# Re-slotting the gated-attention pipeline: decay tiles, query state and the meta-token state spread over numbered slots

A Trainium2 kernel in Tile, reviewed for correctness before it was run.

## The reference

~~~python
import jax
import jax.numpy as jnp
from jax import lax
import numpy as np
D_MODEL = 1024
BATCH = 1
SEQ = 1024
DEPTH = 1
N_META = 16
GLA_WIDTH = D_MODEL // 2
GLA_HEADS = 4
GLA_DV = GLA_WIDTH // GLA_HEADS
GLA_DK = GLA_DV // 2
GLA_QK = GLA_HEADS * GLA_DK
GATE_RANK = 16
GATE_NORM = 16.0
CHUNK = 64
SUB = 16
CONV_CH = D_MODEL - GLA_WIDTH
CONV_K = 3
D_FF = 4 * D_MODEL
EPS = 1e-6
PROJ_SIZES = (GLA_QK, GLA_QK, GLA_WIDTH, GLA_WIDTH, GATE_RANK, CONV_CH, CONV_CH, CONV_CH)
PROJ_WIDTH = 2 * GLA_QK + 2 * GLA_WIDTH + GATE_RANK + 3 * CONV_CH
kernel_name = "hymba_gla_shortconv_block"
def rms_norm(x, w):
    xf = x.astype(jnp.float32)
    y = xf * lax.rsqrt(jnp.mean(xf * xf, axis=-1, keepdims=True) + EPS)
    return (y * w.astype(jnp.float32)).astype(x.dtype)
def split_cols(p):
    outs = []
    start = 0
    for s in PROJ_SIZES:
        outs.append(p[..., start:start + s])
        start += s
    return outs
def gla_chunked(q, k, v, gk):
    Bsz, Lp, H, dk = q.shape
    dv = v.shape[-1]
    N = Lp // CHUNK
    S = CHUNK // SUB
    def blk(t):
        return t.reshape(Bsz, N, S, SUB, H, t.shape[-1]).transpose(0, 4, 1, 2, 3, 5)
    q, k, v, gk = blk(q), blk(k), blk(v), blk(gk)
    b = jnp.cumsum(gk.reshape(Bsz, H, N, CHUNK, dk), axis=3).reshape(Bsz, H, N, S, SUB, dk)
    b_end = b[..., -1, :]
    r = jnp.concatenate([jnp.zeros_like(b_end[:, :, :, :1]), b_end[:, :, :, :-1]], axis=3)
    q_r = q * jnp.exp(b - r[..., None, :])
    lower = jnp.arange(S)[:, None] > jnp.arange(S)[None, :]
    expo = r[:, :, :, :, None, None, :] - b[:, :, :, None, :, :, :]
    expo = jnp.where(lower[:, :, None, None], expo, -jnp.inf)
    k_rel = k[:, :, :, None] * jnp.exp(expo)
    a_off = jnp.einsum('bhnsid,bhnstjd->bhnsitj', q_r, k_rel)
    causal = jnp.tril(jnp.ones((SUB, SUB), dtype=bool))
    pair = b[..., :, None, :] - b[..., None, :, :]
    pair = jnp.where(causal[:, :, None], pair, -jnp.inf)
    a_diag = jnp.einsum('bhnsid,bhnsjd,bhnsijd->bhnsij', q, k, jnp.exp(pair))
    eye = jnp.eye(S, dtype=a_off.dtype)
    a = a_off + a_diag[..., None, :] * eye[:, None, :, None]
    a = a.reshape(Bsz, H, N, CHUNK, CHUNK)
    qc = q.reshape(Bsz, H, N, CHUNK, dk)
    kc = k.reshape(Bsz, H, N, CHUNK, dk)
    vc = v.reshape(Bsz, H, N, CHUNK, dv)
    bc = b.reshape(Bsz, H, N, CHUNK, dk)
    o_intra = jnp.einsum('bhnij,bhnjv->bhniv', a, vc)
    b_last = bc[..., -1, :]
    kv = jnp.einsum('bhncd,bhncv->bhndv', kc * jnp.exp(b_last[..., None, :] - bc), vc)
    def step(h, inp):
        decay, kv_n = inp
        return h * decay[..., None] + kv_n, h
    h0 = jnp.zeros((Bsz, H, dk, dv), dtype=q.dtype)
    _, h_prev = lax.scan(step, h0, (jnp.moveaxis(jnp.exp(b_last), 2, 0), jnp.moveaxis(kv, 2, 0)))
    h_prev = jnp.moveaxis(h_prev, 0, 2)
    o_inter = jnp.einsum('bhncd,bhndv->bhncv', qc * jnp.exp(bc), h_prev)
    o = o_intra + o_inter
    return o.transpose(0, 2, 3, 1, 4).reshape(Bsz, Lp, H, dv)
def gla_branch(q, k, v, g, gr, w_gate_up, b_gate, norm_w):
    Bsz, L, _ = q.shape
    f32 = jnp.float32
    qh = q.astype(f32).reshape(Bsz, L, GLA_HEADS, GLA_DK) * (GLA_DK ** -0.5)
    kh = k.astype(f32).reshape(Bsz, L, GLA_HEADS, GLA_DK)
    vh = v.astype(f32).reshape(Bsz, L, GLA_HEADS, GLA_DV)
    gk = jax.nn.log_sigmoid(gr.astype(f32) @ w_gate_up.astype(f32) + b_gate.astype(f32)) / GATE_NORM
    gk = gk.reshape(Bsz, L, GLA_HEADS, GLA_DK)
    front = (-N_META) % CHUNK
    back = (-(front + L)) % CHUNK
    def padf(t):
        return jnp.pad(t, ((0, 0), (front, back), (0, 0), (0, 0)))
    o = gla_chunked(padf(qh), padf(kh), padf(vh), padf(gk))[:, front:front + L]
    o = rms_norm(o, norm_w)
    o = o.reshape(Bsz, L, GLA_WIDTH) * jax.nn.silu(g.astype(f32))
    return o.astype(q.dtype)
def short_conv_branch(cb, cc, cx, conv_w):
    u = cc * cx
    y = lax.conv_general_dilated(
        u, conv_w[:, None, :].astype(u.dtype), window_strides=(1,),
        padding=[(CONV_K - 1, 0)], dimension_numbers=('NWC', 'WIO', 'NWC'),
        feature_group_count=CONV_CH)
    return cb * y
def setup_inputs(seed: int = 0) -> dict:
    key = jax.random.key(seed)
    ks = jax.random.split(key, 14)
    n = jax.random.normal
    return {
        'x': n(ks[0], (BATCH, SEQ, D_MODEL), jnp.float32),
        'meta_tokens': n(ks[1], (N_META, D_MODEL), jnp.float32),
        'norm_mix_w': 1.0 + 0.01 * n(ks[2], (DEPTH, D_MODEL), jnp.float32),
        'w_in': n(ks[3], (DEPTH, D_MODEL, PROJ_WIDTH), jnp.float32) * D_MODEL ** -0.5,
        'w_gate_up': n(ks[4], (DEPTH, GATE_RANK, GLA_QK), jnp.float32) * GATE_RANK ** -0.5,
        'b_gate': 0.1 * n(ks[5], (DEPTH, GLA_QK), jnp.float32),
        'gla_norm_w': 1.0 + 0.01 * n(ks[6], (DEPTH, GLA_DV), jnp.float32),
        'conv_w': n(ks[7], (DEPTH, CONV_K, CONV_CH), jnp.float32) * CONV_K ** -0.5,
        'w_out': n(ks[8], (DEPTH, D_MODEL, D_MODEL), jnp.float32) * D_MODEL ** -0.5,
        'norm_mlp_w': 1.0 + 0.01 * n(ks[9], (DEPTH, D_MODEL), jnp.float32),
        'w_up': n(ks[10], (DEPTH, D_MODEL, D_FF), jnp.float32) * D_MODEL ** -0.5,
        'w_down': n(ks[11], (DEPTH, D_FF, D_MODEL), jnp.float32) * D_FF ** -0.5,
        'norm_final_w': 1.0 + 0.01 * n(ks[12], (D_MODEL,), jnp.float32),
    }
def reference(x, meta_tokens, norm_mix_w, w_in, w_gate_up, b_gate, gla_norm_w, conv_w,
              w_out, norm_mlp_w, w_up, w_down, norm_final_w):
    Bsz = x.shape[0]
    meta = jnp.broadcast_to(meta_tokens.astype(x.dtype)[None], (Bsz, N_META, D_MODEL))
    h = jnp.concatenate([meta, x], axis=1)
    for layer in range(DEPTH):
        hn = rms_norm(h, norm_mix_w[layer])
        proj = hn @ w_in[layer]
        q, k, v, g, gr, cb, cc, cx = split_cols(proj)
        y_gla = gla_branch(q, k, v, g, gr, w_gate_up[layer], b_gate[layer], gla_norm_w[layer])
        y_conv = short_conv_branch(cb, cc, cx, conv_w[layer]).astype(h.dtype)
        mixed = jnp.concatenate([y_gla.astype(h.dtype), y_conv], axis=-1) @ w_out[layer]
        h = h + mixed
        hn = rms_norm(h, norm_mlp_w[layer])
        h = h + jnp.square(jax.nn.relu(hn @ w_up[layer])) @ w_down[layer]
    out = rms_norm(h, norm_final_w)
    return out[:, N_META:]
_first_inputs = setup_inputs
def setup_inputs(seed=0):
    import zlib
    import numpy as np
    out = dict(_first_inputs(seed))
    spreads = {}
    factors = {'norm_mix_w': 4.48,
     'b_gate': 3.429,
     'gla_norm_w': 8.0,
     'norm_mlp_w': 7.164,
     'norm_final_w': 5.758}
    for name, (base, spread) in spreads.items():
        noise = np.random.default_rng([zlib.crc32(name.encode()), seed]).standard_normal(out[name].shape)
        drawn = base * np.exp(spread * noise) if base else spread * noise
        out[name] = jnp.asarray(drawn.astype(out[name].dtype))
    for name, factor in factors.items():
        out[name] = (out[name] * factor).astype(out[name].dtype)
    return out
_narrow_inputs = setup_inputs
def setup_inputs(seed=0):
    out = dict(_narrow_inputs(seed))
    wider = {'norm_mix_w': 3.26, 'gla_norm_w': 12.0, 'norm_mlp_w': 7.97, 'norm_final_w': 6.48}
    for name, times in wider.items():
        mean = out[name].mean()
        out[name] = (mean + times * (out[name] - mean)).astype(out[name].dtype)
    return out
_drawn_inputs = setup_inputs
def setup_inputs(seed=0):
    import zlib
    import numpy as np
    out = dict(_drawn_inputs(seed))
    spreads = {}
    factors = {}
    for name, (base, spread) in spreads.items():
        noise = np.random.default_rng([zlib.crc32(name.encode()), seed]).standard_normal(out[name].shape)
        drawn = base * np.exp(spread * noise) if base else spread * noise
        out[name] = jnp.asarray(drawn.astype(out[name].dtype))
    for name, factor in factors.items():
        out[name] = (out[name] * factor).astype(out[name].dtype)
    return out
~~~

## The kernel before

This version deadlocked:

~~~text
DeadlockException: Deadlock detected!
Tile wh_cx100_2053 (needed by I-2055, InstTensorCopy from kernel.py::60) is waiting for a slot of tag 'whi' of pool 'wp' (bufs=8); all of that tag's slots are held by wh_cb000_1463, wh_cb001_1467, wh_cb010_1473, wh_cb011_1477, wh_cc100_1779, wh_cc101_1783, wh_cc110_1789, wh_cc111_1793.
Tile wr_cb11_2378 (needed by I-2379, InstDMACopy from kernel.py::110) is waiting for a slot of tag 'raw' of pool 'wp' (bufs=3); all of that tag's slots are held by wr_cb10_2368, wr_cx10_2051, wr_cx11_2061.
Tile d32_1_1824 (needed by I-1825, InstTensorTensor from kernel.py::29) is waiting for a slot of tag 'd' of pool 'ga' (bufs=3); all of that tag's slots are held by d64_1_1773, kd_1_1767, qk_1_1771.
Tile y01h_2950 (needed by I-2956, InstTensorCopy from kernel.py::71) is waiting for a slot of tag 's1h' of pool 'units' (bufs=1); all of that tag's slots are held by hn01h_131.
If the tiles on a line above must be live at the same time, raise bufs= for their tag or give some of them another tag.
  line 1006, in kernel: with tile.TileContext(nc) as tc:
~~~

Parts that the change does not touch are left out, as marked.

~~~python
from contextlib import ExitStack, contextmanager
import concourse.bass as bass
import concourse.tile as tile
from concourse import mybir
from concourse.masks import make_identity
from concourse._compat import with_exitstack
F32 = mybir.dt.float32
F32R = mybir.dt.float32r
BF16 = mybir.dt.bfloat16
I32 = mybir.dt.int32
AF = mybir.ActivationFunctionType
ALU = mybir.AluOpType
PSUM = bass.MemoryType.PSUM
P = 128
D = 1024
T = 1024
NMETA = 16
KT = D // P
HALF = 512
DFF = 4096
EPS = 1e-6
CQ, CK, CV, CG, CR, CB, CC, CX = 0, 256, 512, 1024, 1536, 1552, 2064, 2576
LEVELS = [64, 32, 16, 8, 4, 2, 1]
@with_exitstack
def block_kernel(ctx: ExitStack, tc, x, meta, nmix, w_in, wgu, bgate, gnorm, conv_w,
# ... lines 26 to 31 left out
    const = ctx.enter_context(tc.tile_pool(name="const", bufs=1))
    units = ctx.enter_context(tc.tile_pool(name="units", bufs=1))
    wp = ctx.enter_context(tc.tile_pool(name="wp", bufs=8))
    dram = ctx.enter_context(tc.tile_pool(name="dram", bufs=1, space=bass.MemoryType.DRAM))
    nc.scalar.preload_act_table_set("natural_log_exp_and_others")
    ident = const.tile([P, P], F32, name="ident")
    make_identity(nc, ident)
    ones = const.tile([P, P], F32, name="ones")
    nc.vector.memset(ones, 1.0)
    onesv = const.tile([P, P], F32R, name="onesv")
    nc.vector.memset(onesv.bitcast(F32), 1.0 / 128.0)
    epst = const.tile([P, 1], F32, name="epst")
    nc.vector.memset(epst, EPS)
    mhalf = const.tile([P, 1], F32, name="mhalf")
    nc.vector.memset(mhalf, -0.5)
    mone = const.tile([P, 1], F32, name="mone")
    nc.vector.memset(mone, -1.0)
    rs2 = const.tile([P, 8], F32, name="rs2")
    pools = [units]
    def slot(i, part, nm, n=HALF):
        return pools[i // 4].tile([P, 4, n], F32R, tag=f"s{i}{part}", name=f"{nm}{part}")
    def unit(i, nm, n=HALF):
        return slot(i, "h", nm, n), slot(i, "l", nm, n)
    def pair(nm, shape):
        return (wp.tile(shape, F32R, tag="whi", name=f"wh_{nm}"), wp.tile(shape, F32R, tag="wlo", name=f"wl_{nm}"))
    def raw_tile(shape, nm):
        return wp.tile(shape, F32, tag="raw", name=f"wr_{nm}", bufs=3)
# ... lines 59 to 62 left out
    def rstd_of(pool, xt, junk, n, nm):
        ssq = pool.tile([P, 1], F32, tag="ssq", name=f"ssq_{nm}", bufs=3)
        rs = pool.tile([P, 1], F32, tag="rs", name=f"rs_{nm}", bufs=3)
# ... lines 66 to 72 left out
    def queue_after(later, earlier):
        tc.add_manual_dep(later.ins, earlier.ins.name,
# ... lines 75 to 78 left out
    def ordered():
        n = len(nc.cur_bb.bb.instructions)
        yield
        for i in nc.cur_bb.bb.instructions[n:]:
            prev = queue_last.get(i.engine)
            if prev is not None:
                tc.add_manual_dep(i, prev, mybir.DependencyInfo(mybir.DependencyClass.NoSync, mybir.DependencyReason.DATA),
                                  reason="queue order")
            queue_last[i.engine] = i.name
    def load_bc(pool, row, nm):
        t = pool.tile([P, D], F32, tag="wbc", name=nm)
        nc.sync.dma_start(t, row.broadcast_to([P, D]))
        return t
    def load_rows(w, c0, nm):
        out_ = []
        for a in range(4):
            raw = raw_tile([P, 2, HALF], f"{nm}{a}")
            nc.sync.dma_start(raw, w[a * 256:(a + 1) * 256, c0:c0 + HALF].rearrange("(a p) m -> p a m", p=P))
            for b in range(2):
                hl = pair(f"{nm}{a}{b}", [P, HALF])
                split(raw[:, b, :], hl)
                out_.append(hl)
        return out_
    with ExitStack() as p1:
        pm = p1.enter_context(tc.tile_pool(name="pm1", bufs=3, space=PSUM))
        pg = p1.enter_context(tc.tile_pool(name="pg1", bufs=1, space=PSUM))
        gp = p1.enter_context(tc.tile_pool(name="gp", bufs=1))
        def load_cols(w, c0, nm):
            out_ = []
            for a in range(2):
                raw = raw_tile([P, 4, 256], f"{nm}{a}")
                nc.sync.dma_start(raw, w[a * 512:(a + 1) * 512, c0:c0 + 256].rearrange("(a p) m -> p a m", p=P))
                for b in range(2):
                    hl = pair(f"{nm}{a}{b}", [P, 2, 256])
                    split(raw[:, 2 * b:2 * b + 2, :], hl)
                    out_.append(hl)
            return out_
        vo = p1.enter_context(tc.tile_pool(name="vo", bufs=8))
        vm = gp.tile([P, HALF], F32, name="vm")
        def meta_rows(ps, w):
            for k in range(KT):
                xm = hnm[:, k * 32:k * 32 + P]
                nc.tensor.matmul(ps, xm, w[k][0], start=(k == 0), stop=False)
                nc.tensor.matmul(ps, xm, w[k][1], start=False, stop=(k == KT - 1))
        hn = [[None, None], [None, None]]
        OFF = (NMETA, 0)
        NP = (HALF + NMETA) // 2
        hnm = gp.tile([P, KT * 32 + 96], F32R, name="hnm")
        v = []
        with tc.tile_pool(name="st", bufs=2) as st:
            xts, xss = {}, {}
            def load_x(t):
                n = NMETA if t == "m" else P
                xts[t] = st.tile([P, D], F32, tag="xt", name=f"xt_{t}", bufs=3)
                nc.sync.dma_start(xts[t][:n], meta if t == "m" else x[t * P:(t + 1) * P, :])
            def norm(t, act=None, dve=None):
                n = NMETA if t == "m" else P
                xt = xts.pop(t)
                xs = st.tile([P, D], F32, tag="xs", name=f"xs_{t}")
                rs = rstd_of(st, xt[:n], xs[:n], n, f"a{t}")
                if act is not None:
                    queue_after(last_sq[0], act)
                for i in range(2):
                    c = slice(i * HALF, (i + 1) * HALF)
                    last_xs[0] = nc.vector.scalar_tensor_tensor(xs[:n, c], xt[:n, c], rs[:n], wbc[:n, c],
                                                                op0=ALU.mult, op1=ALU.mult)
# ... lines 145 to 147 left out
            def transposes(t):
                xs = xss.pop(t)
                if t == "m":
                    pt = pm.tile([P, KT, NMETA], F32, tag="pm", name="ptm")
                    for k in range(KT):
                        nc.tensor.transpose(pt[:, k, :], xs[:NMETA, k * P:(k + 1) * P], ident[:NMETA, :NMETA])
                    nc.vector.memset(hnm[:, KT * 32:].bitcast(F32), 0.0)
                    hv = hnm[:, 0:KT * 32].rearrange("p (k m) -> p k m", m=32)
                    split_evac(pt, hv[:, :, 0:16], hv[:, :, 16:32])
                    for g in range(2):
                        uh, ul = hn[0][g]
                        split_evac(pt[:, 4 * g:4 * g + 4, :], uh[:, :, 0:NMETA], ul[:, :, 0:NMETA])
                    return
                h, o = divmod(t, 4)
                for g in range(2):
# ... lines 163 to 165 left out
                    pt = pm.tile([P, 4, P], F32, tag="pm", name=f"pt_{t}_{g}")
                    for k in range(4):
                        nc.tensor.transpose(pt[:, k, :], xs[:, (4 * g + k) * P:(4 * g + k + 1) * P], ident)
                    c = slice(OFF[h] + o * P, OFF[h] + (o + 1) * P)
                    hl = split_evac(pt, uh[:, :, c], ul[:, :, c])
                return hl
            wv = []
            last_xs = [None]
            def load_wv(a):
                raw = raw_tile([P, 2, HALF], f"v{a}")
                nc.sync.dma_start(raw, w_in[a * 256:(a + 1) * 256, CV:CV + HALF].rearrange("(a p) m -> p a m", p=P))
                for b in range(2):
                    hl = pair(f"v{a}{b}", [P, HALF])
                    _, lo = split(raw[:, b, :], hl, nc.gpsimd if a > 1 and b else None)
                    if a == 0:
                        queue_after(lo, last_xs[0])
                    wv.append(hl)
                return lo
            v_ps = {}
            def v_part(t, ks):
                if t not in v_ps:
                    v_ps[t] = pm.tile([P, HALF], F32, tag="pm", name=f"v{t}")
                ps = v_ps[t]
                for k in ks:
                    uh, ul = hn[t // 4][k // 4]
                    c = slice(OFF[t // 4] + (t % 4) * P, OFF[t // 4] + (t % 4 + 1) * P)
                    sh, sl = uh[:, k % 4, c], ul[:, k % 4, c]
                    wh, wl = wv[k]
                    nc.tensor.matmul(ps, sh, wh, start=(k == 0), stop=False)
                    nc.tensor.matmul(ps, sl, wh, start=False, stop=False)
                    nc.tensor.matmul(ps, sh, wl, start=False, stop=(k == KT - 1))
                if ks[-1] == KT - 1:
                    vt = vo.tile([P, HALF], F32, tag="vo", name=f"v_{t}")
                    nc.scalar.copy(vt, ps)
                    v.append(vt)
            def v_meta():
                ps = pm.tile([P, HALF], F32, tag="pm", name="vm")
                meta_rows(ps, wv)
                nc.scalar.copy(vm, ps)
            load_x(0)
            wbc = load_bc(st, nmix, "wmix_bc")
            norm(0)
            load_wv(0)
# ... lines 209 to 240 left out
        def proj(wt, m, h, nm, meta=False):
            n, o = (NP, 0) if meta and h == 0 else (HALF, OFF[h])
            pcs = [pm.tile([P, HALF], F32, tag="pm", name=f"pp_{nm}{i}") for i in range(2 if n == NP else 1)]
            for k in range(KT):
# ... lines 245 to 248 left out
                for i, (a, b) in enumerate(((sh, uh), (sh, ul), (sl, uh))):
                    for j, ps in enumerate(pcs):
                        nc.tensor.matmul(ps[:, 0:n], a, b[:, k % 4, o + j * n:o + (j + 1) * n],
                                         start=(k == 0 and i == 0), stop=(k == KT - 1 and i == 2))
            if n == NP:
                return [ps[:, 0:n] for ps in pcs]
            return pcs[0]
        with ExitStack() as p1b:
            ga = p1b.enter_context(tc.tile_pool(name="ga", bufs=2))
            ct = p1b.enter_context(tc.tile_pool(name="ct", bufs=6))
            wgu2 = gp.tile([P, 256], F32, name="wgu2")
# ... lines 260 to 262 left out
            with nc.allow_non_contiguous_dma(reason="small per-channel vectors"):
                bg = gp.tile([P, 2], F32, name="bg")
                nc.sync.dma_start(bg, bgate.rearrange("o (a p) -> p (o a)", p=P))
                gw = gp.tile([P, 1], F32, name="gw")
                nc.sync.dma_start(gw, gnorm.rearrange("o p -> p o"))
                cw = gp.tile([P, 3, 4], F32, name="cw")
# ... lines 269 to 272 left out
            for s in LEVELS[2:]:
                m = gp.tile([P, 64], F32, name=f"mask{s}")
# ... lines 275 to 277 left out
                nc.gpsimd.affine_select(m, m, pattern=[[2 * s, 64 // s], [0, s]], compare_op=ALU.is_ge,
                                        fill=0.0, base=s - 1, channel_multiplier=-1)
                masks.append(m)
            hsel = gp.tile([P, P + 2], F32, name="hsel")
            late(nc.gpsimd.memset(hsel, 0.0))
            nc.gpsimd.memset(hsel[0:64, 2:3], 1.0)
            nc.gpsimd.memset(hsel[64:128, 3:4], 1.0)
            qtb = [gp.tile([P, 2, 256], F32, name=f"qtb{i}") for i in range(2)]
            ktb = [gp.tile([P, 2, HALF], F32, name=f"ktb{i}") for i in range(2)]
            qeb = gp.tile([P, 2, HALF], F32, name="qeb")
            for t in ktb:
                late(nc.gpsimd.memset(t, 0.0))
            NQ = 6
            qT, kT, bT = zip(*[[gp.tile([P, 2, HALF + (nm != "q") * OFF[h]], F32, tag="qkb", name=f"{nm}T{h}", bufs=NQ)
# ... lines 292 to 296 left out
            for a in range(2):
                w = wp.tile([P, 4, P], F32R, tag=("whi", "wlo")[a], name=f"wg{a}")
                nc.gpsimd.memset(w.bitcast(F32), 0.0)
                nc.scalar.copy(w[:, :, 0:16], wr[:, 4 * a:4 * a + 4])
                sub(nc.vector, w[:, :, 16:32], wr[:, 4 * a:4 * a + 4], w[:, :, 0:16].bitcast(F32))
                wg.append(w)
            wq = load_cols(w_in, CQ, "q")
            def k_proj(p, h):
# ... lines 305 to 312 left out
            def gates(zs, p, h):
                n = HALF + OFF[h]
                az = ct.tile([P, HALF + NMETA], F32, tag="ct", name=f"az_{p}{h}")[:, 0:n]
                mn = ct.tile([P, HALF + NMETA], F32, tag="ct", name=f"mn_{p}{h}")[:, 0:n]
                w = n // len(zs)
                for i, z in enumerate(zs):
                    c = slice(i * w, (i + 1) * w)
                    nc.scalar.activation(az[:, c], z, AF.Abs, bias=bg[:, p:p + 1])
                    nc.vector.tensor_scalar(mn[:, c], z, bg[:, p:p + 1], 0.0, op0=ALU.add, op1=ALU.min)
# ... lines 322 to 328 left out
            def gate_input(h):
                np_ = 2 - h
                n = (HALF + OFF[h]) // np_
                g2 = ct.tile([P, HALF + NMETA], F32, tag="ct", name=f"g2_{h}")
                pss = [pm.tile([P, HALF], F32, tag="pm", name=f"gr{h}{i}")[:, 0:n] for i in range(np_)]
                for k in range(KT):
                    for j, u in enumerate(hn[h][k // 4]):
                        for i in range(np_):
                            nc.tensor.matmul(pss[i], wg[k // 4][:, k % 4, :], u[:, k % 4, i * n:(i + 1) * n],
                                             start=(k == 0 and j == 0), stop=(k == KT - 1 and j == 1))
                for i in range(np_):
                    nc.scalar.copy(g2[:, i * n:(i + 1) * n], pss[i])
                return g2
            def gate(g2, p, h):
                np_ = 2 - h
                n = (HALF + OFF[h]) // np_
                zs = [pg.tile([P, HALF], F32, tag="pa", name=f"z{p}{h}{i}", bufs=2)[:, 0:n] for i in range(np_)]
                for i in range(np_):
                    nc.tensor.matmul(zs[i], wgu2[:, p * P:(p + 1) * P], g2[:, i * n:(i + 1) * n],
                                     start=True, stop=True)
                gates(zs, p, h)
            H = [[], []]
            yn, last_exp = {}, [None]
            NC = 4
            abuf = gp.tile([P, NC, 2, 2, P], F32, name="abuf")
            late(nc.gpsimd.memset(abuf, 0.0))
            def meta_k():
                st_ = []
                for p in range(2):
                    bm = bT[0][:, p, 0:NMETA]
                    dm = ga.tile([P, 16], F32, tag="dm", name=f"dm{p}")
                    sub(nc.vector, dm, bm[:, 15:16].broadcast_to([P, 16]), bm)
                    nc.scalar.activation(dm, dm, AF.Exp, scale=1.0 / 16)
                    kd = ga.tile([P, P], F32, tag="kdm", name=f"kdm{p}")
                    nc.vector.memset(kd[:, 32:], 0.0)
                    mul(nc.vector, kd[:, 0:16], kT[0][:, p, 0:NMETA], dm)
                    mul(nc.vector, kd[:, 16:32], kT[0][:, p, 0:NMETA], dm)
                    st_.append(kd)
                return st_
            def meta_h(st_):
                pk = pg.tile([P, HALF], F32, tag="pk", name="pkvm")
                kts = []
                for p in range(2):
                    pt = pg.tile([P, P], F32, tag="pa", name=f"pktm{p}", bufs=2)
                    nc.tensor.transpose(pt, st_[p], ident)
                    kt = ga.tile([P, P], F32, tag="ktm", name=f"ktm{p}")
                    nc.vector.tensor_copy(kt, pt)
                    kts.append(kt)
                for p in range(2):
                    nc.tensor.matmul(pk[:, p * 256:(p + 1) * 256], kts[p], vm[:, p * 256:(p + 1) * 256],
                                     start=True, stop=True)
                for p in range(2):
                    hh = ga.tile([P, P], F32, tag=f"H{p}", name=f"H{p}m", bufs=5)
                    nc.vector.tensor_copy(hh[0:64], pk[0:64, p * 256:p * 256 + P])
                    nc.vector.tensor_copy(hh[64:128], pk[64:128, p * 256 + P:p * 256 + 256])
                    H[p].append(hh)
            def half_steps(h):
                sl = slice(OFF[h], OFF[h] + HALF)
                B, Q, K = bT[h][:, :, sl], qT[h], kT[h][:, :, sl]
                chunks = lambda ap: ap.rearrange("q p (c t) -> q p c t", t=P)
                t = {}
                def dtile(nm):
                    return ga.tile([P, 2, HALF], F32, tag="d", name=f"{nm}_{h}", bufs=3)
                def q_state():
                    e = dtile("eb")
                    nc.scalar.activation(e, B, AF.Exp, scale=1.0 / 16)
                    mul(nc.vector, qeb, Q, e)
                    t["el"] = ga.tile([P, 2, NC], F32, tag="el", name=f"el_{h}")
                    nc.scalar.copy(t["el"], chunks(e)[:, :, :, P - 1])
                def k_state():
                    d = t["kd"] = dtile("kd")
                    sub(nc.gpsimd, chunks(d), chunks(B)[:, :, :, P - 1:P].broadcast_to([P, 2, NC, P]), chunks(B))
                    nc.scalar.activation(d, d, AF.Exp, scale=1.0 / 16)
# ... lines 402 to 405 left out
                def diag():
                    pd = pg.tile([P, NC, P], F32, tag="pk", name=f"pd_{h}")
                    for c in range(NC):
                        for p in range(2):
                            nc.tensor.matmul(pd[:, c, :], t["qk"][:, p, c * P:(c + 1) * P],
                                             hsel[:, 2 - 2 * p:2 - 2 * p + P], start=(p == 0), stop=(p == 1))
                    t["pd"] = pd
                def diag_put():
                    pd = t["pd"]
                    for c in range(NC):
                        nc.vector.copy_predicated(abuf[:, c].rearrange("q p r t -> q (p r) t"),
                                                  ident.bitcast(I32).unsqueeze(1).broadcast_to([P, 4, P]),
                                                  pd[:, c, 0:4].unsqueeze(2).broadcast_to([P, 4, P]))
                def k_transpose(i):
                    pt = pg.tile([P, 2, 2, P], F32, tag="pk", name=f"pkt_{h}_{i}")
                    for c in range(2):
                        for p in range(2):
                            nc.tensor.transpose(pt[:, c, p, :], t["kd"][:, p, (2 * i + c) * P:(2 * i + c + 1) * P], ident)
                    t["pkt"] = pt
                def k_put(i):
                    t["kdt", i] = ga.tile([P, 2, 2, P], F32, tag="kdt", name=f"kdt_{h}_{i}")
                    nc.scalar.copy(t["kdt", i], t["pkt"])
                def state(c):
                    ci = NC * h + c
                    pk = pg.tile([P, 2, P], F32, tag="pk", name=f"pkv_{ci}")
                    for p in range(2):
                        for r in range(2):
                            nc.tensor.matmul(pk[r * 64:r * 64 + 64, p, :], t["kdt", c // 2][:, c % 2, p, r * 64:r * 64 + 64],
                                             v[ci][:, (2 * p + r) * P:(2 * p + r + 1) * P], start=True, stop=True)
                    t["pkv"] = pk
                def state_put(c):
                    ci = NC * h + c
                    pk = t["pkv"]
                    for p in range(2):
                        hh = ga.tile([P, P], F32, tag=f"H{p}", name=f"H{p}_{ci}", bufs=5)
                        nc.vector.scalar_tensor_tensor(hh, H[p][ci], t["el"][:, p, c:c + 1], pk[:, p, :],
                                                       op0=ALU.mult, op1=ALU.add)
                        H[p].append(hh)
                def v5(ap, s):
                    return ap.rearrange("q p (n t s) -> q p n t s", t=2, s=s)
                def decay(li):
                    s = LEVELS[li]
                    d = t["d", li] = v5(dtile(f"d{s}"), s)
                    b = v5(B, s)
                    ref = b[:, :, :, 0, s - 1:s].broadcast_to([P, 2, 256 // s, s])
                    sub(nc.gpsimd, d[:, :, :, 1, :], b[:, :, :, 1, :], ref)
                    sub(nc.gpsimd, d[:, :, :, 0, :], ref, b[:, :, :, 0, :])
                    nc.scalar.activation(d, d, AF.Exp, scale=1.0 / 16)
                def level(li):
                    s = LEVELS[li]
                    d = t["d", li]
                    mul(nc.vector, v5(ktb[li % 2], s)[:, :, :, 0, :], v5(K, s)[:, :, :, 0, :], d[:, :, :, 0, :])
                    mul(nc.vector, qtb[li % 2].rearrange("q p (n s) -> q p n s", s=s),
                        v5(Q, s)[:, :, :, 1, :], d[:, :, :, 1, :])
                def scores(li):
                    s = LEVELS[li]
                    pas = [pg.tile([P, NC, 2, 64], F32, tag="pa", name=f"pa{s}_{h}{r}", bufs=2) for r in range(2)]
                    for c in range(NC):
                        for p in range(2):
                            for r in range(2):
                                rr = slice(r * 64, r * 64 + 64)
                                nc.tensor.matmul(pas[r][:, c, p, :], ktb[li % 2][rr, p, c * P:(c + 1) * P],
                                                 qtb[li % 2][rr, p, c * 64:(c + 1) * 64], start=True, stop=True)
                    t["pa"] = pas
                def scores_put(li):
                    s = LEVELS[li]
                    for r in range(2):
                        a, pa = abuf[:, :, :, r, :], t["pa"][r]
                        if s >= 32:
                            for bl in range(64 // s):
                                r0 = bl * 2 * s
                                nc.scalar.copy(a[r0:r0 + s, :, :, r0 + s:r0 + 2 * s], pa[r0:r0 + s, :, :, bl * s:(bl + 1) * s])
                        else:
                            m = masks[li - 2].bitcast(I32).rearrange("p (n s) -> p n s", s=s)
                            nc.vector.copy_predicated(
                                a.rearrange("q c p (n t s) -> q (c p) n t s", t=2, s=s)[:, :, :, 1, :],
                                m.unsqueeze(1).broadcast_to([P, 2 * NC, 64 // s, s]),
                                pa.rearrange("q c p (n s) -> q (c p) n s", s=s))
                po, sp = {}, {}
                def output(i):
                    for r in range(2):
                        po[i, r] = pg.tile([P, 2, 2, P], F32, tag="po", name=f"po_{h}{i}{r}", bufs=2)
                    for c in range(2):
                        cc = 2 * i + c
                        for p in range(2):
                            for r in range(2):
                                rr = slice(r * 64, r * 64 + 64)
                                nc.tensor.matmul(po[i, r][:, c, p, :], H[p][NC * h + cc][rr], qeb[rr, p, cc * P:(cc + 1) * P],
                                                 start=(c == 0 and p == 0), stop=False)
                    for c in range(2):
                        cc = 2 * i + c
                        for p in range(2):
                            for r in range(2):
                                hd = 2 * p + r
                                nc.tensor.matmul(po[i, r][:, c, p, :], v[NC * h + cc][:, hd * P:(hd + 1) * P],
                                                 abuf[:, cc, p, r, :], start=False, stop=(c == 1 and p == 1))
                def square(i, r):
                    of = po[i, r].rearrange("q c p t -> q (c p t)")
                    sq = pg.tile([P, HALF], F32, tag="pa", name=f"sq_{h}{i}{r}", bufs=2)
                    nc.scalar.activation(sq, of, AF.Square)
                    sp[i, r] = [ct.tile([P, HALF], F32R, tag=f"s{x}", name=f"s{x}_{h}{i}{r}", bufs=1) for x in "hl"]
                    split_evac(sq, *sp[i, r])
                def mean(i, r):
                    ms = t["ms", r] = pg.tile([P, HALF], F32, tag="pa", name=f"ms_{h}{i}{r}", bufs=2)
                    nc.tensor.matmul(ms, onesv, sp[i, r][0], start=True, stop=False)
                    nc.tensor.matmul(ms, onesv, sp[i, r][1], start=False, stop=True)
                def norm_out(i, r):
                    of = po[i, r].rearrange("q c p t -> q (c p t)")
                    y = vo.tile([P, 2, 2, P], F32, tag="vo", name=f"yn_{h}{i}{r}")
                    yf = y.rearrange("q c p t -> q (c p t)")
                    ms = t["ms", r]
                    nc.scalar.activation(yf, ms, AF.Ln, bias=epst)
                    last = nc.scalar.activation(yf, yf, AF.Exp, scale=-0.5)
                    nc.vector.scalar_tensor_tensor(yf, of, gw, yf, op0=ALU.mult, op1=ALU.mult)
                    yn[h, i, r] = y
                    last_exp[0] = last
                st = lambda f, *a: (lambda: f(*a))
                L = range(2)
                pe = {0: [st(k_transpose, 0)], 1: [st(k_transpose, 1)], 2: [st(diag)]}
                pe.update({3 + li: [st(scores, li)] for li in range(7)})
                for c in range(NC - h):
                    pe[4 + c].append(st(state, c))
                rest = {n: [] for n in range(17)}
                rest[0] += [st(decay, 1)]
                rest[1] += [st(k_put, 0), st(level, 0), st(q_state)]
                rest[2] += [st(k_put, 1), st(decay, 2), st(level, 1)]
                rest[3] += [st(diag_put), st(decay, 3)]
                for li in range(7):
                    rest[4 + li].append(st(scores_put, li))
                    if li < 5:
                        rest[4 + li].append(st(level, li + 2))
                    if li < 3:
                        rest[4 + li].append(st(decay, li + 4))
                for c in range(NC - h):
                    rest[5 + c].append(st(state_put, c))
                for i in L:
                    n = 10 + 2 * i
                    pe[n] = [st(output, i)]
                    rest[n + 1] += [st(square, i, r) for r in L]
                    pe[n + 1] = [st(mean, i, r) for r in L]
                    rest[n + 2] += [st(norm_out, i, r) for r in L]
                return [k_state, diag_mul, st(decay, 0)], pe, rest
            first, pe, rest = zip(*[half_steps(h) for h in range(2)])
            START = (0, 10)
            slots = [0]
            def slot_rest():
                for h in range(2):
                    for f in rest[h].get(slots[0] - START[h], []):
                        f()
            def slot_pe():
                for h in range(2):
                    for f in pe[h].get(slots[0] - START[h], []):
                        f()
                slots[0] += 1
                if slots[0] == 2:
                    meta_h(km)
                if slots[0] == START[1]:
                    for f in first[1]:
                        f()
            with ordered():
                k_proj(0, 0)
                k_proj(1, 0)
                g2 = gate_input(0)
                k_proj(0, 1)
                gate(g2, 0, 0)
                k_proj(1, 1)
                gate(g2, 1, 0)
                g2 = gate_input(1)
            wcc = load_cols(w_in, CC, "cc0")
            with ordered():
                q_proj(0, 0)
                km = meta_k()
                gate(g2, 0, 1)
                q_proj(1, 0)
# ... lines 580 to 589 left out
            for jj in range(2):
# ... lines 591 to 595 left out
                def put_c(ps):
                    u = cs_[m, h] = ct.tile([P, HALF + NMETA], F32, tag="ct", name=f"cs{jj}{m}{h}")
# ... lines 598 to 602 left out
                def put_x(ps):
# ... lines 604 to 610 left out
                    y = cs_[m, h] = ct.tile([P, HALF + NMETA], F32, tag="ct", name=f"y{j}{h}")
# ... lines 612 to 615 left out
                def put_b(ps):
                    if m == 0:
                        ycp[h] = gp.tile([P, 2, HALF], F32, tag="qkb", name=f"yc{j}{h}", bufs=NQ)
# ... lines 619 to 636 left out
            yu = [[None, None], [None, None]]
            wsg.append(load_cols(w_in, CG + 256, "g1"))
            sgs = {}
            for h in range(2):
                for j in range(4):
                    ps = proj(wsg[j // 2], j % 2, h, f"g{j}{h}")
                    sg = ct.tile([P, HALF + 2], F32, tag="ct", name=f"sg{j}{h}")
# ... lines 644 to 654 left out
    pools.append(ctx.enter_context(tc.tile_pool(name="units2", bufs=1, reuse_waits="tile")))
    pm = {t: ctx.enter_context(tc.tile_pool(name=f"pm2{t}", bufs=4, space=PSUM, reuse_waits="tile")) for t in "ab"}
    def bank(tag, nm):
        return pm[tag].tile([P, HALF], F32, tag=tag, name=nm)
    def plus(eng, o, a, b):
        return eng.tensor_tensor(o, a, b, op=ALU.add)
    hD = [dram.tile([P, D], F32, name=f"hD{t}") for t in range(8)]
    hidD = [{p: dram.tile([P, 4, HALF], F32, name=f"hid{c}_{p}") for p in "1256734"} for c in range(4)]
    NG = DFF // 256
    NE = 11
    def mm3(ps, lh, rh, n, start):
        for k in range(n):
            sh, sl = lh(k)
            xh, xl = rh(k)
            nc.tensor.matmul(ps, sh, xh, start=start and k == 0, stop=False, skip_group_check=not start)
            nc.tensor.matmul(ps, sh, xl, start=False, stop=False, skip_group_check=not start)
            nc.tensor.matmul(ps, sl, xh, start=False, stop=(k == n - 1), skip_group_check=not start)
    bu = {}
    def up_load(g):
        raws = []
        for kk in range(2):
            raw = raw_tile([P, 4, 256], f"up{g}{kk}")
            nc.sync.dma_start(raw, w_up[kk * 512:(kk + 1) * 512, g * 256:(g + 1) * 256].rearrange("(a p) m -> p a m", p=P))
            raws.append(raw)
        return raws
    def up_sums(g, raws, pool):
        a11, a21 = raws[0][:, :, 0:P], raws[0][:, :, P:2 * P]
        a12, a22 = raws[1][:, :, 0:P], raws[1][:, :, P:2 * P]
        s1, s2, s3, s4 = (pool.tile([P, 4, P], F32, tag="S", name=f"S{i}_{g}", bufs=4) for i in range(1, 5))
# ... lines 684 to 695 left out
    ps3 = up_stack.enter_context(tc.tile_pool(name="ps3", bufs=1))
    ops, srcs, evacs = {}, {}, []
    ORDER = "1265734"
# ... lines 699 to 718 left out
    def up_first(g):
        e1 = ps3.tile([P, HALF], F32, tag="e1", name=f"e1_{g}", bufs=2)
        pa, pb = banks[g] = bank("a", f"ua{g}"), bank("b", f"ub{g}")
        up_prod(g, "1", pa, True)
        nc.scalar.copy(e1, pa)
        up_prod(g, "2", pb, True)
        plus(nc.vector, e1, pb, e1)
# ... lines 726 to 728 left out
    with tc.tile_pool(name="p2", bufs=1, reuse_waits="tile") as p2:
# ... lines 730 to 732 left out
        def load_x(n, t):
            xt = p2.tile([P, HALF], F32, tag="x", name=f"xr{n}_{t}", bufs=5)
            nc.sync.dma_start(xt, x[t * P:(t + 1) * P, n * HALF:(n + 1) * HALF])
            return xt
        def w_out_tile(n, t):
            h, o = divmod(t, 4)
            ps = bank("ba"[n], f"mo{n}{t}")
            c = slice(o * P, (o + 1) * P)
            mm3(ps, lambda k: (yu[h][k // 4][0][:, k % 4, c], yu[h][k // 4][1][:, k % 4, c]), lambda k: wo[k], KT, True)
            return ps
        def residual(n, t, ps, ht):
            plus(nc.vector, ht, ps, ht)
            nc.sync.dma_start(hD[t][:, n * HALF:(n + 1) * HALF], ht)
            xs = p2.tile([P, HALF], F32, tag="xs", name=f"xs{n}_{t}", bufs=3)
            mul(nc.vector, xs, ht, wbc[:, n * HALF:(n + 1) * HALF])
            junk = p2.tile([P, HALF], BF16, tag="junk", name=f"j{n}_{t}", bufs=1)
            sq = p2.tile([P, 1], F32, tag=f"sq{n}", name=f"sq{n}_{t}", bufs=(8, 2)[n])
# ... lines 750 to 757 left out
        def transposes(n, t, xs):
            pt = bank("ab"[n], f"pt2_{n}_{t}").rearrange("p (k c) -> p k c", c=P)
            for k in range(4):
                nc.tensor.transpose(pt[:, k, :], xs[:, k * P:(k + 1) * P], ident)
            return pt
        def cols(p, o):
            return tuple(u[:, :, o * P:(o + 1) * P] for u in bu[p])
        b11f, t1f, b21f, sq0 = {}, {}, {}, {}
        def b_ops(n, t, pt):
            h, o = divmod(t, 4)
            if n == 0 and h == 0:
                if t == 0:
                    bu["1"] = unit(4, "B11")
                f = b11f[o] = p2.tile([P, 4, P], F32, tag="b11", name=f"b11f{o}", bufs=4)
                nc.scalar.copy(f, pt)
                split(f, cols("1", o))
            elif n == 0:
                if o == 0:
                    bu["5"] = unit(6, "T1")
                f = t1f[o] = p2.tile([P, 4, P], F32, tag="t1", name=f"t1f{o}", bufs=4)
                sub(nc.vector, f, pt, b11f[o])
                split(f, cols("5", o))
            elif h == 0:
                if t == 0:
                    bu["2"] = unit(5, "B21")
                f = b21f[o] = p2.tile([P, 4, P], F32, tag="b21", name=f"b21f{o}", bufs=4)
                nc.scalar.copy(f, pt)
                split(f, cols("2", o))
            else:
                if o == 0:
                    bu["3"], bu["6"] = unit(0, "B22"), unit(1, "T2")
                t2 = p2.tile([P, 4, P], F32, tag="t2", name=f"t2_{o}", bufs=2)
                sub(nc.vector, t2, pt, t1f[o])
                split(t2, cols("6", o))
                split(pt, cols("3", o))
                sub(nc.vector, b11f[o], t2, b11f[o])
                sub(nc.vector, b21f[o], b21f[o], t2)
# ... lines 795 to 824 left out
    with tc.tile_pool(name="p3", bufs=1, reuse_waits="tile") as p3:
        raws[2] = up_load(2)
        hp = ctx.enter_context(tc.tile_pool(name="hp", bufs=1, side="right", reuse_waits="tile"))
        hres = []
        def load_h(pool, ts):
            for t in ts:
                ht = pool.tile([P, D], F32, name=f"h{t}")
                nc.sync.dma_start(ht, hD[t])
                hres.append(ht)
        for g in range(NG):
            if g and g + 2 < NG:
# ... lines 836 to 838 left out
            def evac(ps, nm):
                e = p3.tile([P, HALF], F32, tag="e", name=f"{nm}_{g}", bufs=NE)
                evacs.append(nc.scalar.copy(e, ps))
                return e
            if g > 1:
                up_first(g)
            pa, pb = banks.pop(g)
            pc = bank("b", f"uc{g}")
            up_ready(g + 1, "12" if g else "")
            up_prod(g, "6", pa, False)
            ev = evac(pa, "ev")
            up_ready(g + 1, "6")
            up_prod(g, "5", pc, True)
            e5 = evac(pc, "e5")
            up_ready(g + 1, "5")
            up_prod(g, "7", pa, False)
            ew = evac(pa, "ew")
            up_ready(g + 1, "7")
            plus(nc.gpsimd, ew, ew, e5)
# ... lines 858 to 861 left out
            s1, s2, s4 = (p3.tile([P, HALF], F32, tag="e", name=f"hs{i}_{g}", bufs=NE) for i in "124")
# ... lines 863 to 868 left out
            up_ready(g + 1, "3")
            up_prod(g, "4", pa, False)
            e4 = p3.tile([P, HALF], F32, tag="e", name=f"e4_{g}", bufs=NE)
            nc.scalar.activation(e4, pa, AF.Relu)
            put(g, e4, "2")
            sub(nc.vector, s4, e4, s2)
# ... lines 875 to 877 left out
    with tc.tile_pool(name="p4", bufs=1, reuse_waits="tile") as p4:
        D_ORDER = "1256734"
# ... lines 880 to 898 left out
        def prep(c):
            nm = f"{c}"
            def emit(p, a, b, n):
# ... lines 902 to 907 left out
                for t in range(4):
                    hl = pair(f"d{nm}{p}{t}", [P, 4, P])
                    split(a[:, :, t * P:(t + 1) * P], hl)
                    av.append(hl)
                    if fine:
                        split(b[:, t, :], (u[0][:, t, :], u[1][:, t, :]))
# ... lines 914 to 944 left out
        def square(t, n, add):
            junk = p4.tile([P, HALF], BF16, tag="junk", name=f"fj{t}{n}", bufs=2)
            q = p4.tile([P, 1], F32, name=f"fs{t}{n}")
            nc.scalar.activation(junk, hres[t][:, n * HALF:(n + 1) * HALF], AF.Square, accum_out=q)
            if t in ssq:
                nc.gpsimd.tensor_scalar(q, q, 1.0 / D, ssq[t], op0=ALU.mult, op1=ALU.add)
                nc.gpsimd.tensor_tensor(q, q, mhalf, op=ALU.pow)
                for m in (1 - n, n):
                    xs = p4.tile([P, HALF], F32, tag="xs", name=f"of_{t}{m}", bufs=4)
# ... lines 954 to 988 left out
def kernel(**inputs):
# ... lines 990 to 998 left out
    for name in names:
# ... lines 1000 to 1003 left out
        args.append(nc.dram_tensor(f"in_{name}", a.shape, mybir.dt.from_np(a.dtype), kind="ExternalInput").ap())
    args.append(nc.dram_tensor("out_0", (T, D), F32, kind="ExternalOutput").ap())
# ... lines 1006 to 1010 left out
~~~

## The change

The change re-times the steps of the two half-sequence GLA pipelines so that the three-buffer `d` tag always has a slot released before the next tile asks for one. `decay(1)` and `decay(2)` move to step 3, each later `level` runs in the same step as its scores, and `q_state` moves to step 2. The meta-token state, formerly one burst, is split into transpose, put, matmul and copy steps placed at steps 1 to 4 of the first half. The projections should keep TensorE fed while the other engines prepare the next step.

~~~diff
--- before.py
+++ after.py
@@ -364,24 +364,28 @@
                     mul(nc.vector, kd[:, 0:16], kT[0][:, p, 0:NMETA], dm)
                     mul(nc.vector, kd[:, 16:32], kT[0][:, p, 0:NMETA], dm)
                     st_.append(kd)
                 return st_
-            def meta_h(st_):
-                pk = pg.tile([P, HALF], F32, tag="pk", name="pkvm")
-                kts = []
+            mt = {}
+            def meta_transpose():
                 for p in range(2):
-                    pt = pg.tile([P, P], F32, tag="pa", name=f"pktm{p}", bufs=2)
-                    nc.tensor.transpose(pt, st_[p], ident)
-                    kt = ga.tile([P, P], F32, tag="ktm", name=f"ktm{p}")
-                    nc.vector.tensor_copy(kt, pt)
-                    kts.append(kt)
+                    mt["t", p] = pg.tile([P, P], F32, tag="pa", name=f"pktm{p}", bufs=2)
+                    nc.tensor.transpose(mt["t", p], km[p], ident)
+            def meta_put():
                 for p in range(2):
-                    nc.tensor.matmul(pk[:, p * 256:(p + 1) * 256], kts[p], vm[:, p * 256:(p + 1) * 256],
+                    mt["k", p] = ga.tile([P, P], F32, tag="ktm", name=f"ktm{p}")
+                    nc.vector.tensor_copy(mt["k", p], mt["t", p])
+            def meta_state():
+                mt["h"] = pg.tile([P, HALF], F32, tag="pk", name="pkvm")
+                for p in range(2):
+                    nc.tensor.matmul(mt["h"][:, p * 256:(p + 1) * 256], mt["k", p], vm[:, p * 256:(p + 1) * 256],
                                      start=True, stop=True)
+            def meta_h():
                 for p in range(2):
                     hh = ga.tile([P, P], F32, tag=f"H{p}", name=f"H{p}m", bufs=5)
-                    nc.vector.tensor_copy(hh[0:64], pk[0:64, p * 256:p * 256 + P])
-                    nc.vector.tensor_copy(hh[64:128], pk[64:128, p * 256 + P:p * 256 + 256])
+                    for r in range(2):
+                        rr = slice(r * 64, r * 64 + 64)
+                        nc.vector.tensor_copy(hh[rr], mt["h"][rr, p * 256 + r * P:p * 256 + (r + 1) * P])
                     H[p].append(hh)
             def half_steps(h):
                 sl = slice(OFF[h], OFF[h] + HALF)
                 B, Q, K = bT[h][:, :, sl], qT[h], kT[h][:, :, sl]
@@ -525,18 +529,22 @@
                 pe.update({3 + li: [st(scores, li)] for li in range(7)})
                 for c in range(NC - h):
                     pe[4 + c].append(st(state, c))
                 rest = {n: [] for n in range(17)}
-                rest[0] += [st(decay, 1)]
-                rest[1] += [st(k_put, 0), st(level, 0), st(q_state)]
-                rest[2] += [st(k_put, 1), st(decay, 2), st(level, 1)]
-                rest[3] += [st(diag_put), st(decay, 3)]
+                rest[1] += [st(k_put, 0), st(level, 0)]
+                rest[2] += [st(k_put, 1), st(q_state)]
+                rest[3] += [st(diag_put), st(decay, 1), st(decay, 2)]
+                if h == 0:
+                    pe[1].append(meta_transpose)
+                    rest[2].append(meta_put)
+                    pe[3].append(meta_state)
+                    rest[4].append(meta_h)
                 for li in range(7):
                     rest[4 + li].append(st(scores_put, li))
-                    if li < 5:
-                        rest[4 + li].append(st(level, li + 2))
-                    if li < 3:
-                        rest[4 + li].append(st(decay, li + 4))
+                    if li < 6:
+                        rest[4 + li].append(st(level, li + 1))
+                    if li < 4:
+                        rest[4 + li].append(st(decay, li + 3))
                 for c in range(NC - h):
                     rest[5 + c].append(st(state_put, c))
                 for i in L:
                     n = 10 + 2 * i
@@ -556,10 +564,8 @@
                 for h in range(2):
                     for f in pe[h].get(slots[0] - START[h], []):
                         f()
                 slots[0] += 1
-                if slots[0] == 2:
-                    meta_h(km)
                 if slots[0] == START[1]:
                     for f in first[1]:
                         f()
             with ordered():
~~~

## The check

The check is the build for the chip, then a run in the instruction-level simulator with its race detector on. The run must end, and the outputs must be finite and agree with the reference within bounds. The ways it can end:

A. it passes
B. a data race: two accesses to the same memory (SBUF, PSUM or DRAM) that nothing orders, a PSUM bank conflict among them
C. a semaphore race: a wait that different increments can meet, or an increment or clear that is not ordered with a wait and can change what the wait sees
D. deadlock or hang: instructions wait on each other for ever, whether the build finds the cycle, the simulator stops, or the run times out
E. NaN or inf turns up in an output or on the way
F. wrong values: finite, but they differ from the reference by more than the check allows
G. a read of memory that was never written or still holds another tile's data, or an access out of bounds
H. the build refuses the kernel: no space, an operand or instruction that the hardware rules do not allow, or a check of the builder such as low-precision accumulation
I. the chip stops the program with an error

## The review, before the run

**Order of emission.** `slot_rest` runs `rest[h]` at `slots[0] - START[h]`. `slot_pe` runs `pe[h]` at the same number and only then does `slots[0] += 1`. So `rest[n]` always precedes `pe[n]`. With `START = (0, 10)`, step k of half 1 falls in slot 10+k.

**Tag `d`, 3 slots (the old deadlock).** Half 1 takes `kd`, `qk` and `d64` after slot 9, when `level(6)` of half 0 has released the last `d1`.
- `level(0)` in slot 11 frees `d64`, and `eb` takes a slot in slot 12.
- `k_transpose(1)` (slot 11), `diag` (slot 12) and the end of `q_state` (slot 12) free all three, before `d32` and `d16` in slot 13.
- After that, each `level(li + 1)` precedes `decay(li + 3)` in the same step.

No request stands ahead of its release on an engine queue.

**Tag `pk`, 1 bank.** Half 0 runs pkt0, pkt1, pd, pkvm, then pkv0 to pkv3. Each is read in the next `rest`, before the next `pe`. Safe.

**Tag `pa`, 2 banks.** `meta_transpose` takes both in `pe[1]`, `meta_put` frees them in `rest[2]`, and `scores(0)` comes in `pe[3]`. In slot 13, `mean(1, r)` of half 0 holds both while `scores(0)` of half 1 waits. The release is the Ln in `rest[0][14]`, which needs `ms` but nothing from `scores(0)`.

The driver loop is partly hidden. The instruction numbers in the old deadlock message fit a projection emitted before `slot_rest` and nothing emitted after `slot_pe`. That order has no cycle here. A `gate` hidden between `pe[1]` and `rest[2]` would be a risk, but it looks unlikely.

**Tags `sh`/`sl`, 1 buffer.** `square(i, 1)` waits for `mean(i, 0)` on TensorE, which does not depend on it. Safe.

**Meta state.** `km` is a closure variable set before slot 1. The row and column slices in `meta_h` equal the old ones. `meta_h` at `rest[4]` fills `H[p][0]` before `state_put(0)` at `rest[5]`. Tag `H` with 5 buffers is enough.

**`ktb`/`qtb`.** `level(li)` comes before `scores(li)` and after `scores(li - 2)`. Stale key rows stay finite, and `scores_put` does not copy them.

**`abuf`, one tile for both halves.** Half 0 last reads it in `output(1)`, `pe[12]`, slot 12. Half 1 first writes it in `diag_put`, step 3, slot 13. Safe by one slot.

**`qeb`, one tile for both halves: the least trusted place.** It is allocated once, `qeb = gp.tile([P, 2, HALF], F32, name="qeb")`. `q_state` writes all of it with `mul(nc.vector, qeb, Q, e)`. `output(i)` reads `qeb[rr, p, cc * P:(cc + 1) * P]`.
- Half 0 runs `output(0)` in slot 10 and `output(1)` in slot 12, since `n = 10 + 2 * i`.
- Half 1's `q_state` is now in `rest[2]`, which is slot 12.
- In slot 12 `slot_rest` runs before `slot_pe`, so the overwrite is emitted before half 0's `output(1)` reads columns 256 to 511.

The old position, slot 11, had the same fault, but that version never got past the build. Tile orders accesses by program order. The write waits for `output(0)`, and `output(1)` then waits for the write. No race and no stale-slot report arises. The matmul simply takes `q * exp(b)` of tokens 768–1023 for tokens 256–511.

This spoils the inter-chunk term of chunks 2 and 3 of half 0. That term is largest in the first few rows of each chunk, where `exp(b)` is still nearest one. The head RMS norm and `gla_norm_w` of about 8 bring the result to full scale in `mixed`. All values stay finite. A kernel that splits operands into high and low parts for near-fp32 accuracy should face bounds far tighter than this error.

Putting `q_state` at step 3 or later, or giving `qeb` one copy per half, would remove the fault.

**Numerics otherwise.** The exponent signs and the 1/16 scales are unchanged.

Chances: A 4%, B 1%, C 1%, D 10%, E 1%, F 80%, G 1%, H 2%, I 0%.

Forecast: F

## The result

The version gave wrong values.

~~~text
output 0 (1, 1024, 1024): relative error 4.043e-02 (under 2e-2 is asked for); farthest at (0, 386, 917): -0.26951345801353455 for -8.747968673706055
~~~

## The repair

A later version passed the same check. Against the failing version:

~~~diff
--- before.py
+++ after.py
@@ -525,20 +525,20 @@
                     last_exp[0] = last
                 st = lambda f, *a: (lambda: f(*a))
                 L = range(2)
                 pe = {0: [st(k_transpose, 0)], 1: [st(k_transpose, 1)], 2: [st(diag)]}
                 pe.update({3 + li: [st(scores, li)] for li in range(7)})
                 for c in range(NC - h):
                     pe[4 + c].append(st(state, c))
                 rest = {n: [] for n in range(17)}
                 rest[1] += [st(k_put, 0), st(level, 0)]
-                rest[2] += [st(k_put, 1), st(q_state)]
-                rest[3] += [st(diag_put), st(decay, 1), st(decay, 2)]
+                rest[2] += [st(k_put, 1)]
+                rest[3] += [st(diag_put), st(q_state), st(decay, 1), st(decay, 2)]
                 if h == 0:
                     pe[1].append(meta_transpose)
                     rest[2].append(meta_put)
                     pe[3].append(meta_state)
                     rest[4].append(meta_h)
                 for li in range(7):
                     rest[4 + li].append(st(scores_put, li))
                     if li < 6:
                         rest[4 + li].append(st(level, li + 1))
@@ -548,19 +548,19 @@
                     rest[5 + c].append(st(state_put, c))
                 for i in L:
                     n = 10 + 2 * i
                     pe[n] = [st(output, i)]
                     rest[n + 1] += [st(square, i, r) for r in L]
                     pe[n + 1] = [st(mean, i, r) for r in L]
                     rest[n + 2] += [st(norm_out, i, r) for r in L]
                 return [k_state, diag_mul, st(decay, 0)], pe, rest
             first, pe, rest = zip(*[half_steps(h) for h in range(2)])
-            START = (0, 10)
+            START = (0, 11)
             slots = [0]
             def slot_rest():
                 for h in range(2):
                     for f in rest[h].get(slots[0] - START[h], []):
                         f()
             def slot_pe():
                 for h in range(2):
                     for f in pe[h].get(slots[0] - START[h], []):
                         f()
~~~

## Which parts matter

Each of these was run through the same check:

- only the part of the repair at lines 534 to 535 (from `rest[2] += [st(k_put, 1), st(q_state)]`) of the failing version: passed the check
- only the part of the repair at lines 557 to 557 (from `START = (0, 10)`) of the failing version: passed the check

## Why

**The shared buffer.** `qeb` is allocated once for both halves: `qeb = gp.tile([P, 2, HALF], F32, name="qeb")`. Each half's `q_state` fills it with `mul(nc.vector, qeb, Q, e)`. Each half's `output(i)` reads a quarter of its columns per chunk: `qeb[rr, p, cc * P:(cc + 1) * P]` with `cc = 2 * i + c`.

**The order of emission.** `slot_pe` ends with `slots[0] += 1`, so for one slot number the `rest` steps are emitted before the `pe` steps whenever the two functions are called in turn. With `START = (0, 10)`:

- Half 0 runs `output(0)` at slot 10 and `output(1)` at slot 12, from `n = 10 + 2 * i` and `pe[n] = [st(output, i)]`.
- Half 1 runs `q_state` at slot 10 + 2 = 12, from `rest[2] += [st(k_put, 1), st(q_state)]`.
- In slot 12 half 1's `q_state` is emitted first and half 0's `output(1)` second.

So `output(1)` of half 0 reads columns 256 to 511 of a tile that already holds half 1's product. Tokens 256 to 511 are given the decayed queries of tokens 768 to 1023. The states `H[p]`, the values `v` and the scores in `abuf` still belong to half 0, so only the inter-chunk term is wrong.

**Why the message is a value error.** Dependencies follow the order in which the code emits accesses. The overwrite waits for `output(0)`, and `output(1)` waits for the overwrite. Every access is ordered, and the bytes are written and belong to one live tile. What remains is finite, wrong numbers.

The farthest point is token 386. That is chunk 3 of half 0, row 2 (386 − 3 × 128 = 2), inside the damaged range. Early in a chunk `exp(b)` has decayed little, so the inter-chunk term is large there. The relative error is 4.043e-02 against a bound of 2e-2, about twice the limit.

The version before the change had `q_state` in `rest[1]`, which is slot 11 for half 1. That also lies before slot 12, but the build stopped in a deadlock first. The change moved the step one slot later, and one more slot was needed.

**The repair.** It has two parts, and each alone passed:

- Moving `q_state` to `rest[3]`, with `START` still `(0, 10)`, puts half 1's write at slot 13.
- Changing `START` to `(0, 11)`, with `q_state` still in `rest[2]`, also puts it at slot 13.

What the two share is that the write now comes after `output(1)` of slot 12, so it has to wait for that read. This cures the fault. The part runs show that neither part is needed once the other is present. Together they place the write at slot 14 and add one slot of margin.

Within `rest[3]`, the place of `st(q_state)` between `diag_put` and the decays does not bear on the order against `output(1)`, since all of slot 13 comes after slot 12; no other place was run. The split meta steps and the moved `decay` and `level` calls stand unchanged in both passing runs, so they are not the fault. Giving `qeb` one copy per half would remove the sharing itself (not run; it costs another 4 KiB per partition, and the space was not checked).

**Not settled.** The message names only the single farthest element. No run shows that the error is confined to tokens 256 to 511.

## On a chip

The same wrong numbers would be expected on a chip, with no error raised, because the emitted order itself puts the overwrite before the read and the waits enforce that order. This rests on the code; no chip run is shown.

## The review in hindsight

The review named the cause and the letter. The deciding step was to turn relative steps into slot numbers for both halves: "Half 1's `q_state` is now in `rest[2]`, which is slot 12", set beside half 0's `output(1)`, also in slot 12, with `rest` emitted before `pe`. It also saw that the order is enforced and therefore gives neither a race nor a stale-slot report. Its remedy, "at step 3 or later", matches the part run that passed.

One claim was too strong: "should face bounds far tighter than this error". The bound was 2e-2 and the error 4.043e-02, a factor of two. The split into high and low parts says nothing about the check's bound, and nothing printed before the run stated it. The forecast of wrong values therefore stood on a narrower margin than the review gave it.

## What to carry to other kernels

When two passes of a software pipeline overlap, list every tile that is allocated once and shared by both. Put the last read of the first pass and the first write of the second on one absolute time scale. A framework that orders accesses by emission will faithfully enforce a wrong order, so silence from a race detector does not clear such a tile. When steps are moved to cure a deadlock, repeat this count for each one: the moved `q_state` was still one slot too early, and one slot more passed the check.
